# A change to a kernel

A Trainium2 kernel in raw Bass. Each change is traced through the code before it is run; then its result is given, and at the end why.

## The inputs

From the reference program:

~~~python
D_MODEL = 1024
BATCH = 1
SEQ = 256
DEPTH = 2
CTX_LEN = 256
GRID_W = 64
N_HEADS = 8
N_KV_HEADS = 2
HEAD_DIM = 64
ATTN_W = N_HEADS * HEAD_DIM
KV_W = N_KV_HEADS * HEAD_DIM
CONV_W = D_MODEL - ATTN_W
MIX_W = ATTN_W + CONV_W
IN_W = ATTN_W + 2 * KV_W + 2 * CONV_W
CONV_K = 31
D_FF = 2816
N_EXPERTS = 8
TOP_K = 2
Q_BLOCK = 128
ROPE_THETA = 10000.0
EPS = 1e-6
kernel_name = "hybrid_attn_conformer_moe_prefix_dit"
_drawn_inputs = setup_inputs
def setup_inputs(seed: int = 0) -> dict:
    key = jax.random.key(seed)
    ks = jax.random.split(key, 32)
    f32 = jnp.float32
    n_dense = (DEPTH + 1) // 2
    n_moe = DEPTH // 2
    def nrm(k, shape, scale):
        return jax.random.normal(k, shape, f32) * scale
    return dict(
        x=nrm(ks[0], (BATCH, SEQ, D_MODEL), 1.0),
        c=nrm(ks[1], (BATCH, D_MODEL), 1.0),
        ctx=nrm(ks[2], (BATCH, CTX_LEN, D_MODEL), 1.0),
        c_ctx=nrm(ks[3], (D_MODEL,), 1.0),
        w_ada=nrm(ks[4], (DEPTH, D_MODEL, 6 * D_MODEL), D_MODEL ** -0.5),
        b_ada=nrm(ks[5], (DEPTH, 6 * D_MODEL), 0.01),
        norm1_g=1.0 + nrm(ks[6], (DEPTH, D_MODEL), 0.01),
        w_in=nrm(ks[7], (DEPTH, D_MODEL, IN_W), D_MODEL ** -0.5),
        q_norm_g=1.0 + nrm(ks[8], (DEPTH, HEAD_DIM), 0.01),
        k_norm_g=1.0 + nrm(ks[9], (DEPTH, HEAD_DIM), 0.01),
        dw_w=nrm(ks[10], (DEPTH, CONV_K, CONV_W), CONV_K ** -0.5),
        dw_b=nrm(ks[11], (DEPTH, CONV_W), 0.01),
        conv_ln_g=1.0 + nrm(ks[12], (DEPTH, CONV_W), 0.01),
        conv_ln_b=nrm(ks[13], (DEPTH, CONV_W), 0.01),
        w_out=nrm(ks[14], (DEPTH, MIX_W, D_MODEL), MIX_W ** -0.5),
        norm2_g=1.0 + nrm(ks[15], (DEPTH, D_MODEL), 0.01),
        ffn_w1=nrm(ks[16], (n_dense, D_MODEL, D_FF), D_MODEL ** -0.5),
        ffn_w3=nrm(ks[17], (n_dense, D_MODEL, D_FF), D_MODEL ** -0.5),
        ffn_w2=nrm(ks[18], (n_dense, D_FF, D_MODEL), D_FF ** -0.5),
        router_w=nrm(ks[19], (n_moe, D_MODEL, N_EXPERTS), D_MODEL ** -0.5),
        router_b=nrm(ks[20], (n_moe, N_EXPERTS), 0.01),
        exp_w1=nrm(ks[21], (n_moe, N_EXPERTS, D_MODEL, D_FF), D_MODEL ** -0.5),
        exp_w3=nrm(ks[22], (n_moe, N_EXPERTS, D_MODEL, D_FF), D_MODEL ** -0.5),
        exp_w2=nrm(ks[23], (n_moe, N_EXPERTS, D_FF, D_MODEL), D_FF ** -0.5),
        final_g=1.0 + nrm(ks[24], (D_MODEL,), 0.01),
    )
def setup_inputs(seed=0):
    import zlib
    import numpy as np
    out = dict(_drawn_inputs(seed))
    spreads = {}
    factors = {'norm1_g': 8.0,
     'q_norm_g': 8.0,
     'k_norm_g': 8.0,
     'dw_b': 8.0,
     'conv_ln_g': 4.259,
     'conv_ln_b': 5.171,
     'router_b': 30.343,
     'final_g': 32.361,
     'norm2_g': 3.202}
    for name, (base, spread) in spreads.items():
        noise = np.random.default_rng([zlib.crc32(name.encode()), seed]).standard_normal(out[name].shape)
        drawn = base * np.exp(spread * noise) if base else spread * noise
        out[name] = __import__('jax').numpy.asarray(drawn.astype(out[name].dtype))
    for name, factor in factors.items():
        out[name] = (out[name] * factor).astype(out[name].dtype)
    return out
~~~

## The kernel

This version passes the check below. Parts that the changes do not touch are left out, as marked.

~~~python
from contextlib import ExitStack
import concourse.bass as bass
from concourse import mybir
ALU = mybir.AluOpType
ACT = mybir.ActivationFunctionType
F32 = mybir.dt.float32
F32R = mybir.dt.float32r
AX = mybir.AxisListType.X
P = 128
D = 1024
KT = D // P
S = 256
# ... lines 13 to 21 left out
NE = 8
EPS = 1e-6
C = 128
ROUNDS = -(-S // C)
BIG = 1000.0
# ... lines 27 to 40 left out
HIS = 5
CH = 6
TILES = [4, 4, 4, 4, 4, 2]
# ... lines 44 to 64 left out
H_UNIT, Y_UNIT, UNITS = unit_numbers()
CONSTS = ["ident", "mean_d", "mean_head", "mean_conv", "rot", "halves", "before", "ones"]
COS = len(CONSTS) * P
SIN = COS + S
IOTA = SIN + S
REV = IOTA + ROUNDS * C
NCONST = REV + NE
def backbone(nc, t, out):
    with ExitStack() as ctx:
        def sb(name, cols, rows=P):
            return ctx.enter_context(nc.sbuf_tensor(name, [rows, cols], F32))
        def sem(name):
            return ctx.enter_context(nc.semaphore(name))
# ... lines 78 to 84 left out
        xT = sb("xT", KT * TT)
        hT_base = nc.sbuf_base
        hT = sb("hT", KT * TT)
        hT_r = view("hT_halves", KT * TT, hT_base, 0)
        scr_base = nc.sbuf_base
        scr = sb("scratch", 8192)
        scr_r = view("scratch_halves", 8192, scr_base, 0)
        con = sb("constants", NCONST)
        vec1 = sb("vec1", 120)
# ... lines 94 to 100 left out
        rw = sb("router_w", KT * NE)
        rb = sb("router_b", NE)
        att = sb("softmax_stats", 4 * 32)
        rt = sb("router_state", 2 * 80)
        posm = sb("slot_of_token", 2 * NE)
        comb = sb("gate_of_token", 2 * NE)
        gate_col = sb("gate_of_slot", 2)
        small = sb("mask_of_token", 2 * NE)
        eps = sb("eps", 1)
        spare = sb("spare", 8)
        most = ctx.enter_context(nc.sbuf_tensor("most_tokens_of_an_expert", [P, 1], mybir.dt.int32))
        bank = [ctx.enter_context(nc.psum_tensor(f"bank{i}", [P, 512], F32)) for i in range(8)]
        xv = xT[:, :].rearrange("p (c t) -> p c t", c=KT)
        hv = hT[:, :].rearrange("p (c t) -> p c t", c=KT)
        xtok = hT[:, :].rearrange("p (n d) -> p n d", n=4)
        def const(name):
            i = CONSTS.index(name) * P
            return con[:, i:i + P]
        ident = const("ident")
# ... lines 120 to 127 left out
        assert o + 1792 + 4 * P <= 8192
        acc = [ring[:, TAIL + i * 512:TAIL + (i + 1) * 512] for i in range(NC)]
        tmpB = [ring[:, TAIL + 2048 + i * 512:TAIL + 2560 + i * 512] for i in range(2)]
# ... lines 131 to 139 stand in the diff
        xg_hi = [hT_r[:, i * 2048:i * 2048 + 1024].rearrange("p (k t) -> p k t", k=KT) for i in range(2)]
        xg_lo = [hT_r[:, i * 2048 + 1024:i * 2048 + 2048].rearrange("p (k t) -> p k t", k=KT) for i in range(2)]
        xT_r = view("xT_halves", KT * TT, xT_base, 0)
        sel = [xT[:, i * TT + S:(i + 1) * TT].rearrange("p (n t) -> p n t", n=2) for i in range(2)]
        selT = [xT_r[0:C, (2 + i) * TT + S:(3 + i) * TT] for i in range(2)]
# ... lines 145 to 148 left out
        def lo_unit(v):
# ... lines 150 to 156 stand in the diff
        mods = [mod[:, l * 96:(l + 1) * 96].rearrange("p (m v) -> p m v", v=2) for l in range(2)]
        gains = [[gain[:, (2 * l + i) * 16:(2 * l + i + 1) * 16].rearrange("p (m v) -> p m v", v=2)
# ... lines 159 to 171 left out
        L = [{n: sem(f"{n}_{l}") for n in names} | once for l in range(2)]
        const_in, rows_in, x_in, vec_in = sem("const_in"), sem("rows_in"), sem("x_in"), sem("vec_in")
        vec_mm, vec_ready, xt_mm, xt_ready, silu_ready = (
            sem("vec_mm"), sem("vec_ready"), sem("xt_mm"), sem("xt_ready"), sem("silu_ready"))
        f_mm, f_silu, a_ready, y_mm, x2 = sem("f_mm"), sem("f_silu"), sem("a_ready"), sem("y_mm"), sem("x2")
        hi_ready, lo_ready, y_part = sem("hi_ready"), sem("lo_ready"), sem("y_part")
# ... lines 178 to 191 stand in the diff
        dve_chain = sem("dve_chain")
        most_ready = sem("most_ready")
        eps_ready = sem("eps_ready")
# ... lines 195 to 197 left out
        def slot(n, k, w, at=0, halves=False):
# ... lines 199 to 246 left out
        last = {}
# ... lines 248 to 282 left out
        def tap_order(l):
# ... lines 284 to 287 left out
            done, steps = [0] * NC, []
# ... lines 289 to 293 left out
            assert all(d in (0, TAPS) for d in done)
            return steps
        TAP_STEPS = [4 * TAPS, 3 * TAPS]
# ... lines 297 to 315 stand in the diff
            sp.dma_start(rows[0:48, 0:P], t["b_ada"][0].rearrange("(a p) -> a p", p=P)).then_inc(rows_in, 16)
            sp.dma_start(rows[48:96, 0:P], t["b_ada"][1].rearrange("(a p) -> a p", p=P)).then_inc(rows_in, 16)
            sp.dma_start(rows[96:104, 0:P], t["c"].rearrange("b (a p) -> (b a) p", p=P)).then_inc(rows_in, 16)
            sp.dma_start(rows[104:112, 0:P], t["c_ctx"].rearrange("(a p) -> a p", p=P)).then_inc(rows_in, 16)
            sp.dma_start(rows[112:120, 0:P], t["final_g"].rearrange("(a p) -> a p", p=P)).then_inc(rows_in, 16)
# ... lines 321 to 339 left out
            def expert_weights(r):
# ... lines 341 to 357 left out
                for g in range(NG):
                    first(g)
# ... lines 360 to 370 stand in the diff
            pe.wait_ge(const_in, 16)
            pe.wait_ge(rows_in, 16 * 12)
            pe.transpose(bank[7][:, 0:120], rows[0:120, 0:P], ident[0:120, 0:120])
# ... lines 374 to 402 left out
            def norm_stat(sq, src, k, T):
                pe.wait_ge(sq, k + 1)
                for b in range(T // P):
                    i = mm(bank[4][32 * b:32 * b + 32, 0:P], const("mean_d")[:, 0:32], src[:, k, b * P:(b + 1) * P],
                           start=(k == 0), stop=(k == KT - 1))
                if k == KT - 1:
                    i.then_inc(norm_mm, 1)
            def norm_broadcast(number, T, ps=bank[5]):
                pe.wait_ge(norm_inv, number)
                for b in range(T // P):
                    i = mm(ps[:, b * P:(b + 1) * P], ident[0:T // 4, 32 * b:32 * b + 1].to_broadcast([T // 4, P]),
                           rstd[0:T // 4, 0:P], start=True, stop=True)
                i.then_inc(norm_spread, 1)
            for l in range(2):
# ... lines 417 to 466 left out
                for i_ in range(7):
                    if i_ < 5:
                        j = QK_ORDER[i_]
                        T = TQ if j < 4 else TT
# ... lines 471 to 610 left out
                    out_tile(j, range(NC, KT)).then_inc(m["wo_mm"], 1)
# ... lines 612 to 614 left out
                    out_tile(j, range(KT)).then_inc(m["wo_mm"], 1)
# ... lines 616 to 623 left out
                if l == 0:
# ... lines 625 to 668 left out
                    for d in range(KT):
                        second_row(NF - 1, d).then_inc(y_mm, 1)
                        if d < 4:
# ... lines 672 to 726 stand in the diff
                    pe.wait_ge(a_tok, NG * r + g + 1)
                    for q in range(TILES[g % CH]):
                        i = pe.transpose(bank[6][:, q * C:(q + 1) * C], act_tok[:, q * P:(q + 1) * P], ident)
                    i.then_inc(a_mm, 1)
                def unit_first(g, m, part):
# ... lines 732 to 736 left out
                    ps = bank[2 * (g % 2) + m][0:C, 0:TILES[j] * P]
                    pe.wait_ge(unit_lo, v + 1)
                    for q in range(kk):
# ... lines 740 to 742 left out
                        i = mm(ps, xg_hi[e % 2][:, k, :], lo[:, q, :], start=False, stop=(k == KT - 1))
                    i.then_inc(unit_done, 1)
                def second(g):
# ... lines 746 to 755 stand in the diff
                        pe.wait_ge(unit_lo, v + 1)
                        for i_ in range(2):
                            q = 2 * part + i_
                            a, z = j == 0 and q == 0, j == CH - 1 and q == 1
                            for d in range(2):
                                ps = bank[4 + d][0:C, :]
                                cols = slice(d * 512, (d + 1) * 512)
                                mm(ps, aT_hi[:, q, :], hi[:, i_, cols], start=a, stop=False)
# ... lines 764 to 772 stand in the diff
                        for part in range(halves(j)):
# ... lines 774 to 787 stand in the diff
                                gather(e + 1, r, 1)
                            if e < NE - 1 and at == (4, 0):
                                slots_of_tokens(e + 1, r)
                            unit_first(g, m, part)
                    if g:
# ... lines 793 to 810 stand in the diff
            act.dma_start(xtok[:, 0:2, :], t["x"][0].rearrange("(n p) d -> p n d", p=P)).then_inc(x_in, 16)
# ... lines 812 to 821 left out
            def root_table(i):
                f(spare[0:1, i:i + 1], eps[0:1, 0:1], ACT.Sqrt)
            def norm_root(number, T, done, ps=bank[4]):
                act.wait_ge(norm_mm, number)
                f(rstd[0:T // 4, 0:P], ps[0:T // 4, 0:P], ACT.Sqrt, bias=eps[0:T // 4, 0:1]).then_inc(done, 1)
# ... lines 827 to 833 left out
            def modulation_rows(l, b):
# ... lines 835 to 838 left out
                f(mrow[turn % 2], bank[6][:, :], ACT.Copy).then_inc(mod_row, 1)
            for c in range(KT):
# ... lines 841 to 847 stand in the diff
                        i = f(h, h, ACT.Identity, bias=mods[l][:, 24 * which + c, sg:sg + 1],
                              scale=gains[l][which][:, c, sg:sg + 1])
# ... lines 850 to 867 left out
            def split_hi(v, end=UNITS):
                if v < end:
                    if v >= HIS:
                        act.wait_ge(unit_done, v - HIS + 1)
                    act.wait_ge(unit_in[v % RAW], 16 * (v // RAW + 1))
                    f(hi_unit(v), raw_unit(v), ACT.Copy).then_inc(unit_hi, 1)
            for l in range(2):
# ... lines 875 to 902 left out
                for st in range(6):
                    if st < 5:
                        T = TQ if QK_ORDER[st] < 4 else TT
# ... lines 906 to 964 left out
                for c in range(NC):
                    act.wait_ge(m["ln_scaled"], c + 1)
                    f(hv[:, NC + c, 0:TQ], acc[c][:, 0:TQ], ACT.Silu,
                      bias=vec2[:, 48 + 4 * l + c:49 + 4 * l + c],
                      scale=vec2[:, 40 + 4 * l + c:41 + 4 * l + c]).then_inc(m["mix_ready"], 1)
# ... lines 970 to 974 left out
                for c in range(KT):
                    act.wait_ge(m["x1"], ns * (c + 1))
                    f(sq2[:, c, 0:TQ], xv[:, c, 0:TQ], ACT.Square).then_inc(m["sq2"], 1)
# ... lines 978 to 980 left out
                act.wait_ge(m["ln_scaled"], NC)
# ... lines 982 to 987 stand in the diff
                        if n == NF - 1:
# ... lines 989 to 998 left out
                        second_halves(n)
# ... lines 1000 to 1012 stand in the diff
                    f(selT[e % 2], bank[7][0:C, 0:S], ACT.Copy)
                    f(gate_col[:, e % 2:e % 2 + 1], bank[7][0:C, S:S + 1], ACT.Copy).then_inc(misc_free, 1)
                def gated(g):
                    act.wait_ge(unit_done, UNITS * r + H_UNIT[g, 1, 0])
                    n = TILES[g % CH] * P
                    f(act_tok[:, 0:n], bank[2 * (g % 2)][0:C, 0:n], ACT.Silu).then_inc(a_silu, 1)
                def turned(g):
                    act.wait_ge(a_mm, NG * r + g + 1)
# ... lines 1021 to 1047 stand in the diff
                                gathered(e + 1, 0)
                            if e < NE - 1 and at == (3, 3):
# ... lines 1050 to 1052 left out
                            split_hi(UNITS * r + H_UNIT[g, m, part] + HIS - 1, UNITS * (r + 1))
                    if g:
# ... lines 1055 to 1071 stand in the diff
            def link(ins):
                chain[0] += 1
                ins.then_inc(dve_chain, 1)
                dve.wait_ge(dve_chain, chain[0])
            ts, tt, stt = dve.tensor_scalar, dve.tensor_tensor, dve.scalar_tensor_tensor
# ... lines 1077 to 1083 left out
            def norm_invert(number, T):
                dve.reciprocal(rstd[0:T // 4, 0:P], rstd[0:T // 4, 0:P]).then_inc(norm_inv, 1)
                dve.wait_ge(norm_spread, number)
            def scale(c, T, done):
# ... lines 1088 to 1120 left out
            for l in range(2):
# ... lines 1122 to 1176 left out
                for st in range(6):
                    if st < 5:
                        j = QK_ORDER[st]
                        T = TQ if j < 4 else TT
# ... lines 1181 to 1185 left out
                    if at >= 0:
                        j = QK_ORDER[at]
                        T = TQ if j < 4 else TT
# ... lines 1189 to 1244 left out
                dve.wait_ge(m["x1"], ns * KT)
                dve.wait_ge(m["root"], 8)
                norm_invert(3 * l + 3, TQ)
# ... lines 1248 to 1253 stand in the diff
                if l == 0:
# ... lines 1255 to 1269 left out
                    for c in range(KT):
                        dve.wait_ge(y_mm, c + 1)
# ... lines 1272 to 1319 stand in the diff
                        dve.wait_ge(misc_mm, gather_step(e - 2, r) + 3 if e >= 2 else gather_step(NE - 2 + e, r - 1) + 3)
                    iota = con[:, IOTA + r * C:IOTA + (r + 1) * C]
                    for n in range(2):
                        i = ts(sel[e % 2][:, n, :], iota, pv[:, e, n:n + 1], None, ALU.is_equal)
                    i.then_inc(sel_ready, 1)
# ... lines 1325 to 1331 stand in the diff
                    dve.wait_ge(unit_done, UNITS * r + H_UNIT[g, 1, halves(g % CH) - 1] + 1)
                    n = TILES[g % CH] * P
                    tt(act_tok[:, 0:n], act_tok[:, 0:n], bank[2 * (g % 2) + 1][0:C, 0:n], ALU.mult).then_inc(a_tok, 1)
                def turned(g):
                    dve.wait_ge(a_thi, NG * r + g + 1)
# ... lines 1337 to 1358 stand in the diff
                        for part in range(halves(j)):
                            at = (j, m * halves(j) + part)
# ... lines 1361 to 1373 stand in the diff
                                gathered(e + 1, 0)
                            if e < NE - 1 and at == (3, 3):
                                gathered(e + 1, 1)
                            split_lo(UNITS * r + H_UNIT[g, m, part] + HIS - 2, UNITS * (r + 1))
# ... lines 1378 to 1402 stand in the diff
    m = {
        "ident": np.eye(P),
# ... lines 1405 to 1417 left out
    cols = [np.asarray(m[n], np.float32) for n in CONSTS]
# ... lines 1419 to 1421 left out
    return np.ascontiguousarray(np.concatenate(cols, axis=1), dtype=np.float32)
# ... lines 1423 to 1440 left out
~~~

## The check

Each version is built for the chip and then run in the instruction-level simulator with its race detector on. The run must end, and the outputs must be finite and agree with the reference within bounds. A version can fail by a data race, a semaphore race, a deadlock, NaN or inf, wrong values, a read of memory that it has not written, or a refusal by the build. The simulator fills memory that was never written with NaN and refuses most reads of bytes that still belong to an earlier tile.

## Change 1, to the kernel above

~~~diff
--- before.py
+++ after.py
@@ -131,9 +131,12 @@
         aT = [scr[:, i * 512:(i + 1) * 512] for i in range(16)] + \
              [ring[:, TAIL + i * 512:TAIL + (i + 1) * 512] for i in range(6)]
         h2tok = scr[:, 0:2048].rearrange("p (n d) -> p n d", n=2)
-        fT = scr[:, 2048:4096].rearrange("p (c t) -> p c t", c=KT)
+        ftok = scr[:, 2048:4096].rearrange("p (n h d) -> p n h d", n=2, h=2)
+        gate_b = xv[:, 0:4, 0:S]
+        final_b = xv[:, 4:8, 0:S]
         y_hi = scr_r[0:C, 4096:5120]
         y_lo = scr_r[0:C, 5120:6144]
+        y_tok = scr[0:C, 5120:6144]
         act_tok = scr[0:C, 6144:6656]
         aT_hi = scr_r[:, 6656:7168].rearrange("p (q t) -> p q t", q=4)
         aT_lo = scr_r[:, 7168:7680].rearrange("p (q t) -> p q t", q=4)
@@ -150,7 +153,6 @@
             return lo_r[v % RAW][:, :]
         def hi_unit(v):
             return hi_r[v % HIS][:, :]
-        otok = xT[:, :].rearrange("p (n d) -> p n d", n=4)
         prob = tmpA + [ring[:, OFF[1] + 4096 + i * 512:OFF[1] + 4608 + i * 512] for i in range(2)]
         probT = tmpB + [ring[:, OFF[1] + 5120 + i * 512:OFF[1] + 5632 + i * 512] for i in range(2)]
         sq2 = scr[:, 0:KT * TT].rearrange("p (c t) -> p c t", c=KT)
@@ -178,14 +180,15 @@
         tok_mm, tok_ready, lg_mm, dm_ready, ed_ready, mask_ready, pos_mm, pos_ready = (
             sem(n) for n in ["tok_mm", "tok_ready", "lg_mm", "dm_ready", "ed_ready", "mask_ready",
                              "pos_mm", "pos_ready"])
+        h2_late, gate_ready, final_in = sem("h2_late"), sem("gate_ready"), sem("final_in")
         unit_in = [sem(f"unit_in_{i}") for i in range(RAW)]
         unit_hi, unit_lo, unit_done = sem("unit_hi"), sem("unit_lo"), sem("unit_done")
         sel_ready, misc_mm, misc_hi, misc_free = (
             sem(n) for n in ["sel_ready", "misc_mm", "misc_hi", "misc_free"])
         a_silu, a_tok, a_mm, a_thi, a_tlo = (sem(n) for n in ["a_silu", "a_tok", "a_mm", "a_thi", "a_tlo"])
-        yh_ready, y_ready = sem("yh_ready"), sem("y_ready")
-        xf, sqf, rootf, outn, ot_mm, ot_ready, stored = (
-            sem(n) for n in ["xf", "sqf", "rootf", "outn", "ot_mm", "ot_ready", "stored"])
+        yt_ready, yh_ready, y_ready = sem("yt_ready"), sem("yh_ready"), sem("y_ready")
+        xf, sqf, sumf, rootf, invf, outn, stored = (
+            sem(n) for n in ["xf", "sqf", "sumf", "rootf", "invf", "outn", "stored"])
         norm_mm, norm_inv, norm_spread = once["norm_mm"], once["norm_inv"], once["norm_spread"]
         mod_mm, mod_row, mod_t, mod_done = sem("mod_mm"), sem("mod_row"), sem("mod_t"), sem("mod_done")
         filled = [sem(f"slot_filled_{s}") for s in range(SLOTS)]
@@ -297,19 +300,28 @@
         TAPS_IN = [1, 5, 5, 5, 5, 5, 5]
         segs = [[0, 1], [0]]
         STEPS = 7 * NE
+        FIRST = 6
         def gather_step(e, r):
-            return STEPS * r + (7 * e - 4 if e else 0)
+            return STEPS * r + (FIRST if e + r else 0) + (7 * e - 4 if e else 0)
         def scatter_step(e, r):
-            return STEPS * r + (7 * e + 6 if e < NE - 1 else STEPS - 4)
+            return STEPS * r + FIRST + (7 * e + 6 if e < NE - 1 else STEPS - 4)
+        def gather_bank(e, half):
+            return 6 if e == 0 and half else 7
+        def scatter_bank(e, pr):
+            return [7, 6, 0, 1][pr] if e == NE - 1 else 7
         pv = posm[:, 0:2 * NE].rearrange("p (e n) -> p e n", n=2)
         cv = comb[:, 0:2 * NE].rearrange("p (e n) -> p e n", n=2)
-        def rounds(eng, body):
+        def rounds(eng, body, end):
+            assert ROUNDS == 2
             body(0)
             eng.wait_ge(most_ready, 1)
             n = eng.value_load(most[0:1, 0:1], min_val=0, max_val=S)
-            for r in range(1, ROUNDS):
-                with eng.If(n > r * C):
-                    body(r)
+            with eng.If(n > C):
+                end(0, False)
+                body(1)
+                end(1, True)
+            with eng.Else():
+                end(0, True)
         block = ctx.enter_context(nc.Block())
         @block.sync
         def _(sp):
@@ -360,11 +372,15 @@
                     if g:
                         second(g - 1)
                 second(NG - 1)
-            rounds(sp, expert_weights)
-            for n in range(2):
-                sp.wait_ge(ot_ready, 2 * n + 2)
-                sp.dma_start(out[0, n * P:(n + 1) * P, :], otok[:, 2 + n, :]).then_inc(stored, 16)
-            sp.wait_ge(stored, 32)
+            def rows_stored(r, last):
+                if last:
+                    for n in range(2):
+                        for half in range(2):
+                            sp.wait_ge(outn, 2 * n + half + 1)
+                            sp.dma_start(out[0, n * P:(n + 1) * P, half * 512:(half + 1) * 512],
+                                         ftok[:, n, half, :]).then_inc(stored, 16)
+            rounds(sp, expert_weights, rows_stored)
+            sp.wait_ge(stored, 64)
         @block.tensor
         def _(pe):
             mm = pe.matmul
@@ -672,55 +688,69 @@
                             second_row(NF - 2, d + 4)
                     for d in range(KT):
                         norm_stat(L[1]["sq1"], hv, d, TT)
-            pe.wait_ge(L[1]["h2_ready"], KT)
+            pe.wait_ge(rows_in, 16 * 12)
+            pe.wait_ge(vec_in, 16 * 10)
+            for k in range(KT):
+                if k < 6:
+                    pe.wait_ge(L[1]["h2_ready"], k + 1)
+                else:
+                    pe.wait_ge(h2_late, k - 5)
+                for n in range(2):
+                    i = mm(bank[4 + 2 * n][:, 0:NE], hv[:, k, n * P:(n + 1) * P],
+                           rw[:, k * NE:(k + 1) * NE], start=(k == 0), stop=(k == KT - 1))
+            i.then_inc(lg_mm, 1)
             for b in range(4):
                 for c in range(4):
                     k = (b % 2) * 4 + c
                     i = pe.transpose(bank[b][:, c * P:(c + 1) * P],
                                      hv[:, k, (b // 2) * P:(b // 2 + 1) * P], ident)
                 i.then_inc(tok_mm, 1)
-            pe.wait_ge(rows_in, 16 * 12)
-            pe.wait_ge(vec_in, 16 * 10)
-            for n in range(2):
-                for k in range(KT):
-                    i = mm(bank[4][:, n * NE:(n + 1) * NE], hv[:, k, n * P:(n + 1) * P],
-                           rw[:, k * NE:(k + 1) * NE], start=(k == 0), stop=(k == KT - 1))
-            i.then_inc(lg_mm, 1)
             pe.wait_ge(mask_ready, 1)
             mask = [small[:, 0:NE], small[:, NE:2 * NE]]
             mm(bank[5][:, 0:NE], const("before"), mask[0], start=True, stop=True)
             mm(bank[5][:, NE:2 * NE], const("before"), mask[1], start=True, stop=False)
-            mm(bank[5][:, NE:2 * NE], const("ones"), mask[0], start=False, stop=True)
-            mm(bank[5][:, 2 * NE:3 * NE], const("ones"), mask[0], start=True, stop=False)
-            mm(bank[5][:, 2 * NE:3 * NE], const("ones"), mask[1], start=False, stop=True).then_inc(pos_mm, 1)
+            mm(bank[5][:, NE:2 * NE], const("ones"), mask[0], start=False, stop=True).then_inc(pos_mm, 1)
+            mm(bank[4][:, 0:NE], const("ones"), mask[0], start=True, stop=False)
+            mm(bank[4][:, 0:NE], const("ones"), mask[1], start=False, stop=True).then_inc(pos_mm, 1)
             pe.wait_ge(tok_ready, 4)
             pe.wait_ge(pos_ready, 1)
             def gather(e, r, half):
-                step = gather_step(e, r) + half
                 pe.wait_ge(sel_ready, NE * r + e + 1)
-                pe.wait_ge(misc_free, step)
+                pe.wait_ge(misc_free, gather_step(e, r) + (half if e else 0))
                 for c in range(4):
                     k = half * 4 + c
                     for n in range(2):
-                        i = mm(bank[7][:, c * C:(c + 1) * C], h2tok[:, n, k * P:(k + 1) * P],
+                        i = mm(bank[gather_bank(e, half)][:, c * C:(c + 1) * C], h2tok[:, n, k * P:(k + 1) * P],
                                sel[e % 2][:, n, :], start=(n == 0), stop=(n == 1))
                 i.then_inc(misc_mm, 1)
             def slots_of_tokens(e, r):
                 pe.wait_ge(misc_free, gather_step(e, r) + 2)
+                pe.wait_ge(gate_ready, 1)
                 for n in range(2):
                     pe.transpose(bank[7][0:C, n * P:(n + 1) * P], sel[e % 2][:, n, :], ident)
                 for n in range(2):
                     i = mm(bank[7][0:C, S:S + 1], sel[e % 2][:, n, :], cv[:, e, n:n + 1], start=(n == 0), stop=(n == 1))
                 i.then_inc(misc_mm, 1)
             def scatter(e, r, pr):
-                step = scatter_step(e, r) + pr
-                pe.wait_ge(y_ready, 2 * (NE * r + e + 1))
-                pe.wait_ge(misc_free, step - 1 if e == NE - 1 and pr else step)
-                ps = bank[7 - pr % 2 if e == NE - 1 else 7]
-                for c in range(2):
-                    k = 2 * pr + c
-                    mm(ps[:, c * S:(c + 1) * S], y_hi[:, k * P:(k + 1) * P], selT[e % 2], start=True, stop=False)
-                    i = mm(ps[:, c * S:(c + 1) * S], y_lo[:, k * P:(k + 1) * P], selT[e % 2], start=False, stop=True)
+                half, n = divmod(pr, 2)
+                pe.wait_ge(y_ready, 2 * (NE * r + e) + half + 1)
+                pe.wait_ge(misc_free, scatter_step(e, r) + (pr if e < NE - 1 else 0))
+                ps = bank[scatter_bank(e, pr)][:, :]
+                to = selT[e % 2][:, n * P:(n + 1) * P]
+                mm(ps, to, y_hi[:, half * 512:(half + 1) * 512], start=True, stop=False)
+                mm(ps, to, y_lo[:, half * 512:(half + 1) * 512], start=False, stop=True).then_inc(misc_mm, 1)
+            def residual_rows(pr):
+                half, n = divmod(pr, 2)
+                pe.wait_ge(L[1]["x1"], KT)
+                pe.wait_ge(misc_free, 3 + pr)
+                for c in range(4):
+                    i = pe.transpose(bank[7][:, c * P:(c + 1) * P], xv[:, 4 * half + c, n * P:(n + 1) * P], ident)
+                i.then_inc(misc_mm, 1)
+            def gate_rows(half):
+                pe.wait_ge(misc_free, 7 + half)
+                for c in range(4):
+                    i = mm(bank[7][:, c * P:(c + 1) * P],
+                           mods[1][:, 40 + 4 * half + c, 0:1].to_broadcast([P, P]), ident, start=True, stop=True)
                 i.then_inc(misc_mm, 1)
             def experts(r):
                 def turn(g):
@@ -746,10 +776,12 @@
                     e, j = divmod(g, CH)
                     pe.wait_ge(a_tlo, NG * r + g + 1)
                     if j == 0 and NE * r + e:
-                        pe.wait_ge(y_ready, 2 * (NE * r + e))
+                        pe.wait_ge(yt_ready, 2 * (NE * r + e))
                     for part in range(halves(j)):
-                        if j == 0 and e and part == 0:
-                            scatter(e - 1, r, 1)
+                        if j == 0 and part == 1:
+                            rows_at(e, 1)
+                        if e + r == 0 and j == 1:
+                            gate_rows(part)
                         v = UNITS * r + Y_UNIT[g, part]
                         hi = hi_unit(v).rearrange("p (q n) -> p q n", q=2)
                         lo = lo_unit(v).rearrange("p (q n) -> p q n", q=2)
@@ -764,9 +796,13 @@
                                 mm(ps, aT_lo[:, q, :], hi[:, i_, cols], start=False, stop=False)
                                 i = mm(ps, aT_hi[:, q, :], lo[:, i_, cols], start=False, stop=z)
                         i.then_inc(unit_done, 1)
+                def rows_at(e, pr):
+                    if e:
+                        scatter(e - 1, r, pr)
+                    elif r == 0:
+                        residual_rows(pr)
                 gather(0, r, 0)
                 gather(0, r, 1)
-                slots_of_tokens(0, r)
                 for g in range(NG):
                     e, j = divmod(g, CH)
                     for m in range(2):
@@ -774,14 +810,16 @@
                             at = (j, m * halves(j) + part)
                             if at[1] == 0 and g:
                                 turn(g - 1)
-                            if at == (0, 0):
-                                pe.wait_ge(misc_free, gather_step(e, r) + 2)
-                            if e and at == (1, 2):
-                                scatter(e - 1, r, 0)
-                            if e and at == (2, 0):
-                                scatter(e - 1, r, 2)
-                            if e and at == (2, 2):
-                                scatter(e - 1, r, 3)
+                            if at in [(0, 0), (0, 1)]:
+                                pe.wait_ge(misc_free, gather_step(e, r) + 1 + at[1])
+                            if at == (0, 2) and e == 0:
+                                slots_of_tokens(0, r)
+                            if at == (1, 3):
+                                rows_at(e, 0)
+                            if at == (2, 1):
+                                rows_at(e, 2)
+                            if at == (2, 3):
+                                rows_at(e, 3)
                             if e < NE - 1 and at == (3, 0):
                                 gather(e + 1, r, 0)
                             if e < NE - 1 and at == (3, 2):
@@ -793,18 +831,10 @@
                         second(g - 1)
                 turn(NG - 1)
                 second(NG - 1)
+            def last_scatter(r, last):
                 for pr in range(4):
                     scatter(NE - 1, r, pr)
-            rounds(pe, experts)
-            for k in range(KT):
-                norm_stat(sqf, hv, k, S)
-            norm_broadcast(7, S)
-            pe.wait_ge(outn, KT)
-            for b in range(4):
-                for c in range(4):
-                    k = (b % 2) * 4 + c
-                    i = pe.transpose(bank[b][:, c * P:(c + 1) * P], hv[:, k, (b // 2) * P:(b // 2 + 1) * P], ident)
-                i.then_inc(ot_mm, 1)
+            rounds(pe, experts, last_scatter)
         @block.scalar
         def _(act):
             act.dma_start(con[:, :], t["constants"]).then_inc(const_in, 16)
@@ -841,7 +871,7 @@
                 act.wait_ge(xt_mm, c + 1)
                 f(xv[:, c, :], bank[c % 2][:, :], ACT.Copy).then_inc(xt_ready, 1)
             def shift(m, l, which, done, ready):
-                for c in range(KT):
+                for c in range(6 if which and l else KT):
                     act.wait_ge(m[done], c + 1)
                     for sg in ([0, 1] if which == 0 else segs[l]):
                         h = hv[:, c, sg * S:(sg + 1) * S]
@@ -982,6 +1012,9 @@
                 norm_root(3 * l + 3, TQ, m["root"])
                 if l == 0:
                     act.wait_ge(mod_mm, 4 * 5 + 2)
+                else:
+                    act.wait_ge(m["wo_mm"], KT)
+                    split_hi(3)
                 shift(m, l, 1, "scaled2", "h2_ready")
                 if l == 0:
                     for n in range(NF):
@@ -1000,13 +1033,16 @@
             for b in range(4):
                 act.wait_ge(tok_mm, b + 1)
                 f(scr[:, b * 512:(b + 1) * 512], bank[b][:, :], ACT.Copy).then_inc(tok_ready, 1)
-            for n in range(2):
-                act.wait_ge(dm_ready, n + 1)
-                f(rt[:, 80 * n + 74:80 * n + 75], rt[:, 80 * n + 73:80 * n + 74], ACT.Exp).then_inc(ed_ready, 1)
+            act.wait_ge(dm_ready, 1)
+            f(rt[:, 122:124], rt[:, 120:122], ACT.Exp).then_inc(ed_ready, 1)
+            def rows_out(e, r):
+                for d in range(2):
+                    act.wait_ge(yt_ready, 2 * (NE * r + e) + d + 1)
+                    f(y_hi[:, d * 512:(d + 1) * 512], y_tok[:, d * 512:(d + 1) * 512], ACT.Copy).then_inc(yh_ready, 1)
             def experts(r):
                 def gathered(e, half):
                     act.wait_ge(misc_mm, gather_step(e, r) + half + 1)
-                    f(xg_hi[e % 2][:, 4 * half:4 * half + 4, :], bank[7][:, :].rearrange("p (k t) -> p k t", k=4),
+                    f(xg_hi[e % 2][:, 4 * half:4 * half + 4, :], bank[gather_bank(e, half)][:, :].rearrange("p (k t) -> p k t", k=4),
                       ACT.Copy).then_inc(misc_hi, 1)
                 def slots(e):
                     act.wait_ge(misc_mm, gather_step(e, r) + 3)
@@ -1021,27 +1057,25 @@
                     n = TILES[g % CH]
                     f(aT_hi[:, 0:n, :], bank[6][:, 0:n * C].rearrange("p (q t) -> p q t", q=n),
                       ACT.Copy).then_inc(a_thi, 1)
-                def rows_out(e):
-                    act.wait_ge(unit_done, UNITS * r + Y_UNIT[CH * e + CH - 1, 0] + 1)
-                    if e == 0:
-                        act.wait_ge(misc_free, gather_step(0, r) + 3)
-                    for d in range(2):
-                        f(y_hi[:, d * 512:(d + 1) * 512], bank[4 + d][0:C, :], ACT.Copy,
-                          scale=gate_col[:, e % 2:e % 2 + 1]).then_inc(yh_ready, 1)
-                for v in range(3 if r == 0 else 0, HIS - 1):
+                for v in range(0 if r else HIS - 1, HIS - 1):
                     split_hi(UNITS * r + v, UNITS * (r + 1))
                 gathered(0, 0)
                 gathered(0, 1)
-                slots(0)
                 for g in range(NG):
                     e, j = divmod(g, CH)
                     for m in range(2):
                         for part in range(halves(j)):
                             at = (j, m * halves(j) + part)
-                            if e and at == (1, 0):
-                                rows_out(e - 1)
                             if g and at[1] == 1:
                                 turned(g - 1)
+                            if e and at == (1, 1):
+                                rows_out(e - 1, r)
+                            if e == 0 and at == (0, 2):
+                                slots(0)
+                            if e + r == 0 and at == (3, 0):
+                                act.wait_ge(misc_mm, 7)
+                                act.dma_start(final_b, t["final_g"].rearrange("(a c t) -> a c t", a=1, c=4)
+                                              .to_broadcast([P, 4, S])).then_inc(final_in, 16)
                             if m == 1 and part == 0:
                                 gated(g)
                             if e < NE - 1 and at == (3, 1):
@@ -1055,17 +1089,20 @@
                         for part in range(halves((g - 1) % CH)):
                             split_hi(UNITS * r + Y_UNIT[g - 1, part] + HIS - 1, UNITS * (r + 1))
                 turned(NG - 1)
-                rows_out(NE - 1)
-            rounds(act, experts)
-            root_table(4)
-            for c in range(KT):
-                act.wait_ge(xf, c + 1)
-                f(hv[:, c, 0:S], xv[:, c, 0:S], ACT.Square).then_inc(sqf, 1)
-            norm_root(7, S, rootf)
-            for b in range(4):
-                act.wait_ge(ot_mm, b + 1)
-                f(otok[:, 2 + b // 2, (b % 2) * 512:(b % 2 + 1) * 512], bank[b][:, :],
-                  ACT.Copy).then_inc(ot_ready, 1)
+            def last_rows(r, last):
+                root_table(4 + r)
+                rows_out(NE - 1, r)
+                if last:
+                    for pr in range(4):
+                        half, n = divmod(pr, 2)
+                        act.wait_ge(xf, pr + 1)
+                        f(hT[:, pr * 512:(pr + 1) * 512], ftok[:, n, half, :], ACT.Square,
+                          accum_out=att[:, 2 * n + half:2 * n + half + 1]).then_inc(sqf, 1)
+                    for n in range(2):
+                        act.wait_ge(sumf, n + 1)
+                        f(att[:, 6 + n:7 + n], att[:, 4 + n:5 + n], ACT.Sqrt, bias=eps[:, 0:1],
+                          scale=1 / D).then_inc(rootf, 1)
+            rounds(act, experts, last_rows)
         @block.vector
         def _(dve):
             chain = [0]
@@ -1248,6 +1285,11 @@
                 for c in range(KT + 2):
                     if c < KT:
                         scale(c, TQ, m["scaled2"])
+                    if l == 1 and c >= KT:
+                        dve.wait_ge(m["scaled2"], c - 1)
+                        h = hv[:, c - 2, 0:TQ]
+                        ts(h, h, gains[1][1][:, c - 2, 0:1], mods[1][:, 24 + c - 2, 0:1],
+                           ALU.mult, ALU.add).then_inc(h2_late, 1)
                     if l == 0 and c >= 2:
                         dve.wait_ge(hi_ready, h_count(c - 2))
                         tt(h_lo[c - 2], hv[:, c - 2, :], h_hi[c - 2].bitcast(F32), ALU.subtract).then_inc(lo_ready, 1)
@@ -1272,48 +1314,68 @@
                         for sg in (0, 1):
                             residual(bank[(c + 4) % 8], 0, c, 40, sg, x2)
                     dve.wait_ge(x2, 2 * KT)
-            dve.wait_ge(tok_mm, 4)
-            dve.memset(scr[:, 2048:4096], 0.0)
-            dve.memset(posm[:, :], BIG)
-            link(dve.memset(comb[:, :], 0.0))
-            rev = con[:, REV:REV + NE]
+            def per_token(i):
+                return rt[:, 112 + 2 * i:114 + 2 * i]
+            def spread(a):
+                return a.rearrange("p (n v) -> p n v", v=1).to_broadcast([P, 2, NE])
+            def both(a):
+                return a.rearrange("p (v e) -> p v e", v=1).to_broadcast([P, 2, NE])
+            lg, r1, s1, lg2, r2, s2, t1 = (rt[:, 16 * i:16 * i + 16].rearrange("p (n e) -> p n e", n=2)
+                                           for i in range(7))
+            m1, q1, m2, q2, dm, ed, den, g1, g2 = (per_token(i) for i in range(9))
+            rev = both(con[:, REV:REV + NE])
+            masks = small[:, 0:2 * NE].rearrange("p (n e) -> p n e", n=2)
+            counts = bank[5][:, 0:2 * NE].rearrange("p (n e) -> p n e", n=2)
             dve.wait_ge(lg_mm, 1)
             for n in range(2):
-                b = 80 * n
-                lg, r1, s1, lg2, r2, s2, t1 = (rt[:, b + 8 * i:b + 8 * i + 8] for i in range(7))
-                m1, q1, m2, q2, dm, ed, den, g1, g2 = (rt[:, b + i:b + i + 1] for i in (64, 65, 66, 67, 73, 74, 75, 76, 77))
-                link(tt(lg, bank[4][:, n * NE:(n + 1) * NE], rb[:, :], ALU.add))
-                link(dve.reduce_max(m1, lg, AX))
-                link(stt(out=r1, in0=lg, scalar=m1, in1=rev, op0=ALU.is_equal, op1=ALU.mult))
-                link(dve.reduce_max(q1, r1, AX))
-                link(ts(s1, r1, q1, None, ALU.is_equal))
-                link(stt(out=lg2, in0=s1, scalar=-3e38, in1=lg, op0=ALU.mult, op1=ALU.add))
-                link(dve.reduce_max(m2, lg2, AX))
-                link(stt(out=r2, in0=lg2, scalar=m2, in1=rev, op0=ALU.is_equal, op1=ALU.mult))
-                link(dve.reduce_max(q2, r2, AX))
-                link(ts(s2, r2, q2, None, ALU.is_equal))
-                tt(dm, m2, m1, ALU.subtract).then_inc(dm_ready, 1)
-                i = tt(small[:, n * NE:(n + 1) * NE], s1, s2, ALU.add)
-                if n == 1:
-                    i.then_inc(mask_ready, 1)
-                dve.wait_ge(ed_ready, n + 1)
+                link(tt(lg[:, n, :], bank[4 + 2 * n][:, 0:NE], rb[:, :], ALU.add))
+            link(dve.reduce_max(m1, lg, AX))
+            link(tt(r1, lg, spread(m1), ALU.is_equal))
+            link(tt(r1, r1, rev, ALU.mult))
+            link(dve.reduce_max(q1, r1, AX))
+            link(tt(s1, r1, spread(q1), ALU.is_equal))
+            link(stt(out=lg2, in0=s1, scalar=-3e38, in1=lg, op0=ALU.mult, op1=ALU.add))
+            link(dve.reduce_max(m2, lg2, AX))
+            link(tt(r2, lg2, spread(m2), ALU.is_equal))
+            link(tt(r2, r2, rev, ALU.mult))
+            link(dve.reduce_max(q2, r2, AX))
+            link(tt(s2, r2, spread(q2), ALU.is_equal))
+            tt(masks, s1, s2, ALU.add).then_inc(mask_ready, 1)
+            tt(dm, m2, m1, ALU.subtract).then_inc(dm_ready, 1)
+            dve.wait_ge(mask_ready, 1)
+            link(ts(lg2, masks, -BIG, BIG, ALU.mult, ALU.add))
+            dve.wait_ge(pos_mm, 1)
+            tt(pv.rearrange("p e n -> p n e"), counts, lg2, ALU.add).then_inc(pos_ready, 1)
+            dve.wait_ge(pos_ready, 1)
+            def gates():
+                dve.wait_ge(ed_ready, 1)
                 link(ts(den, ed, 1.0, None, ALU.add))
                 link(dve.reciprocal(g1, den))
                 link(tt(g2, ed, g1, ALU.mult))
-                link(ts(t1, s1, g1, None, ALU.mult))
-                link(stt(out=cv[:, 0:NE, n], in0=s2, scalar=g2, in1=t1, op0=ALU.mult, op1=ALU.add))
-            dve.wait_ge(mask_ready, 1)
-            dve.wait_ge(pos_mm, 1)
-            link(dve.reduce_max(rt[:, 78:79], bank[5][:, 2 * NE:3 * NE], AX))
-            dve.tensor_copy(most[:, :], rt[:, 78:79]).then_inc(most_ready, 1)
-            for n in range(2):
-                far = rt[:, 80 * n:80 * n + 8]
-                link(ts(far, small[:, n * NE:(n + 1) * NE], -BIG, BIG, ALU.mult, ALU.add))
-                i = tt(pv[:, 0:NE, n], bank[5][:, n * NE:(n + 1) * NE], far, ALU.add)
-                if n == 0:
-                    link(i)
-            i.then_inc(pos_ready, 1)
-            dve.wait_ge(pos_ready, 1)
+                link(tt(t1, s1, spread(g1), ALU.mult))
+                link(tt(r2, s2, spread(g2), ALU.mult))
+                tt(cv.rearrange("p e n -> p n e"), r2, t1, ALU.add).then_inc(gate_ready, 1)
+            def fullest():
+                dve.wait_ge(pos_mm, 2)
+                link(dve.reduce_max(den[:, 0:1], bank[4][:, 0:NE], AX))
+                dve.tensor_copy(most[:, :], den[:, 0:1]).then_inc(most_ready, 1)
+            def rows_scaled(e, r):
+                dve.wait_ge(unit_done, UNITS * r + Y_UNIT[CH * e + CH - 1, 0] + 1)
+                dve.wait_ge(misc_free, gather_step(e, r) + 3)
+                for d in range(2):
+                    stt(out=y_tok[:, d * 512:(d + 1) * 512].rearrange("p (a t) -> p a t", a=2),
+                        in0=bank[4 + d][0:C, :].rearrange("p (a t) -> p a t", a=2), scalar=gate_col[:, e % 2:e % 2 + 1],
+                        in1=gate_b[0:C, 2 * d:2 * d + 2, :], op0=ALU.mult, op1=ALU.mult).then_inc(yt_ready, 1)
+            def rows_rest(e, r):
+                for d in range(2):
+                    dve.wait_ge(yh_ready, 2 * (NE * r + e) + d + 1)
+                    cols = slice(d * 512, (d + 1) * 512)
+                    tt(y_lo[:, cols], y_tok[:, cols], y_hi[:, cols].bitcast(F32), ALU.subtract).then_inc(y_ready, 1)
+            def add(e, r, pr, done):
+                half, n = divmod(pr, 2)
+                dve.wait_ge(misc_mm, scatter_step(e, r) + pr + 1)
+                dst = ftok[:, n, half, :]
+                tt(dst, dst, bank[scatter_bank(e, pr)][:, :], ALU.add).then_inc(done, 1)
             def experts(r):
                 def select(e):
                     if NE * r + e >= 2:
@@ -1325,7 +1387,7 @@
                 def gathered(e, half):
                     dve.wait_ge(misc_hi, 2 * (NE * r + e) + half + 1)
                     ks = slice(4 * half, 4 * half + 4)
-                    tt(xg_lo[e % 2][:, ks, :], bank[7][:, :].rearrange("p (k t) -> p k t", k=4),
+                    tt(xg_lo[e % 2][:, ks, :], bank[gather_bank(e, half)][:, :].rearrange("p (k t) -> p k t", k=4),
                        xg_hi[e % 2][:, ks, :].bitcast(F32), ALU.subtract).then_inc(misc_free, 1)
                 def gated(g):
                     dve.wait_ge(a_silu, NG * r + g + 1)
@@ -1337,22 +1399,26 @@
                     n = TILES[g % CH]
                     tt(aT_lo[:, 0:n, :], bank[6][:, 0:n * C].rearrange("p (q t) -> p q t", q=n),
                        aT_hi[:, 0:n, :].bitcast(F32), ALU.subtract).then_inc(a_tlo, 1)
-                def rows_out(e):
-                    for d in range(2):
-                        dve.wait_ge(yh_ready, 2 * (NE * r + e) + d + 1)
-                        cols = slice(d * 512, (d + 1) * 512)
-                        stt(out=y_lo[:, cols], in0=bank[4 + d][0:C, :], scalar=gate_col[:, e % 2:e % 2 + 1],
-                            in1=y_hi[:, cols].bitcast(F32), op0=ALU.mult, op1=ALU.subtract).then_inc(y_ready, 1)
-                def add(e, pr):
-                    dve.wait_ge(misc_mm, scatter_step(e, r) + pr + 1)
-                    dst = fT[:, 2 * pr:2 * pr + 2, :]
-                    ps = bank[7 - pr % 2 if e == NE - 1 else 7]
-                    tt(dst, dst, ps[:, :].rearrange("p (c t) -> p c t", c=2), ALU.add).then_inc(misc_free, 1)
+                def rows_at(e, pr):
+                    half, n = divmod(pr, 2)
+                    if e:
+                        add(e - 1, r, pr, misc_free)
+                    elif r == 0:
+                        dve.wait_ge(misc_mm, 3 + pr + 1)
+                        dve.tensor_copy(ftok[:, n, half, :], bank[7][:, :]).then_inc(misc_free, 1)
+                def gate_rows(half):
+                    dve.wait_ge(misc_mm, 7 + half + 1)
+                    dve.tensor_copy(gate_b[:, 2 * half:2 * half + 2, :],
+                                    bank[7][:, :].rearrange("p (a t) -> p a t", a=2)).then_inc(misc_free, 1)
                 select(0)
+                if r == 0:
+                    gates()
                 for v in range(3 if r == 0 else 0, HIS - 2):
                     split_lo(UNITS * r + v, UNITS * (r + 1))
                 gathered(0, 0)
                 gathered(0, 1)
+                if r == 0:
+                    fullest()
                 for g in range(NG):
                     e, j = divmod(g, CH)
                     for m in range(2):
@@ -1361,13 +1427,15 @@
                             if g and at[1] == 1:
                                 turned(g - 1)
                             if e and at == (1, 1):
-                                rows_out(e - 1)
-                            if e and at == (1, 3):
-                                add(e - 1, 0)
-                            if e and at == (2, 1):
-                                add(e - 1, 2)
-                            if e and at == (2, 3):
-                                add(e - 1, 3)
+                                rows_scaled(e - 1, r)
+                            if e and at == (1, 2):
+                                rows_rest(e - 1, r)
+                            if at == (2, 0):
+                                rows_at(e, 1)
+                            if at == (2, 2):
+                                rows_at(e, 2)
+                            if e + r == 0 and at == (3, 0):
+                                gate_rows(1)
                             if e < NE - 1 and at == (2, 2):
                                 select(e + 1)
                             if e < NE - 1 and at == (3, 1):
@@ -1378,25 +1446,42 @@
                     gated(g)
                     if g:
                         for part in range(halves((g - 1) % CH)):
-                            if e and j == 1 and part == 1:
-                                add(e - 1, 1)
+                            if j == 1 and part == 0:
+                                rows_at(e, 0)
+                            if j == 2 and part == 0:
+                                rows_at(e, 3)
+                            if e + r == 0 and j == 2 and part == 1:
+                                gate_rows(0)
                             split_lo(UNITS * r + Y_UNIT[g - 1, part] + HIS - 2, UNITS * (r + 1))
                 turned(NG - 1)
-                rows_out(NE - 1)
+            def last_rows(r, last):
+                rows_scaled(NE - 1, r)
+                rows_rest(NE - 1, r)
                 for pr in range(4):
-                    add(NE - 1, pr)
-                dve.wait_ge(misc_free, STEPS * (r + 1))
-            rounds(dve, experts)
-            for c in range(KT):
-                x = xv[:, c, 0:S]
-                stt(out=x, in0=fT[:, c, :], scalar=mods[1][:, 40 + c, 0:1], in1=x,
-                    op0=ALU.mult, op1=ALU.add).then_inc(xf, 1)
-            dve.wait_ge(xf, KT)
-            dve.wait_ge(rootf, 1)
-            norm_invert(7, S)
-            for c in range(KT):
-                stt(out=hv[:, c, 0:S], in0=xv[:, c, 0:S], scalar=vec1[:, 112 + c:113 + c], in1=bank[5][:, 0:S],
-                    op0=ALU.mult, op1=ALU.mult).then_inc(outn, 1)
+                    add(NE - 1, r, pr, xf if last else misc_free)
+                if last:
+                    def sum_of_squares(n):
+                        dve.wait_ge(sqf, 3 + n)
+                        tt(att[:, 4 + n:5 + n], att[:, 2 * n:2 * n + 1], att[:, 2 * n + 1:2 * n + 2],
+                           ALU.add).then_inc(sumf, 1)
+                    def inverse(n):
+                        dve.wait_ge(rootf, n + 1)
+                        dve.reciprocal(att[:, 8 + n:9 + n], att[:, 6 + n:7 + n]).then_inc(invf, 1)
+                    def rows_normalised(n):
+                        dve.wait_ge(invf, n + 1)
+                        for half in range(2):
+                            row = ftok[:, n, half, :].rearrange("p (a t) -> p a t", a=2)
+                            stt(out=row, in0=row, scalar=att[:, 8 + n:9 + n], in1=final_b[:, 2 * half:2 * half + 2, :],
+                                op0=ALU.mult, op1=ALU.mult).then_inc(outn, 1)
+                    sum_of_squares(0)
+                    inverse(0)
+                    sum_of_squares(1)
+                    dve.wait_ge(xf, 4)
+                    dve.wait_ge(final_in, 16)
+                    rows_normalised(0)
+                    inverse(1)
+                    rows_normalised(1)
+            rounds(dve, experts, last_rows)
 def tables():
     import numpy as np
     i = np.arange(P)
~~~

### Trace

**Step 1. The hunks in order.**
- Views: `fT` becomes token-major `ftok` (scr 2048:4096). `gate_b`/`final_b` lie over `xv` chunks 0-3/4-7, cols 0:S. `y_tok` shares bytes with `y_lo`. `otok` goes.
- Semaphores `h2_late, gate_ready, final_in, yt_ready, sumf, invf` are added; `ot_mm, ot_ready` go.
- `FIRST = 6` shifts steps; `gather_bank`, `scatter_bank`; `rounds` gets If/Else with `end`.
- SP: four stores, `stored` 64.
- PE: logits per k into banks 4 and 6, counts in banks 5 and 4, row-form scatter, `residual_rows`, `gate_rows`, final transposes gone.
- - ACT: `shift` with `which` = 1 covers 6 chunks in layer 1, `split_hi(3)` early, one Exp, `rows_out` from `y_tok`, `final_g` DMA, square sums with `accum_out`.
- DVE: two late shifts, router on [P,2,8], `gates`, `fullest`, `rows_scaled`, `rows_rest`, row normalisation.

**Step 2. Does the misc count agree between PE, ACT and DVE?**
PE, round 0, e=0: gathers give `misc_mm` 1 and 2, slots at (0,2) give 3, and `rows_at(0,0)` at (1,3) gives 4. `second(0)` part 1 gives 5, (2,1) gives 6, (2,3) gives 7, and `second(1)` calls `gate_rows` for 8 and 9.
DVE waits for 4 at the end of g=1, 5 at (2,0), 6 at (2,2), 7 and 8 at the end of g=2, and 9 at (3,0). These match `3 + pr + 1` and `7 + half + 1`.
`gather_step(1,0)` = 6+3 = 9. `scatter_step(0,0)` = 12 follows gathers 10, 11 and slots 12; `gather_step(2,0)` = 16.
For e=7, `gather_step` is 51 and `scatter_step(6)` is 54 to 58; e=7 scatters take 59 to 62. `gather_step(0,1)` = 56+6 = 62. Round 1 has no residual steps, and `gather_step(1,1)` = 65. All agree.

**Step 3. Can `misc_free` be met by mixed increments?**
ACT increments it only in `slots`. PE issues slots after `gather_step + 2`, and the next misc operation waits for +3 or more, so its ACT and DVE increments are serial. The e=7 scatters wait only for 58, and their consumers are all DVE adds in order.

**Step 4. Does any engine block in a circle?**
At (1,1) for e≥1, ACT's `rows_out` waits for `yt_ready`. DVE reaches `rows_scaled` after `turned`, which needs `a_thi`, and ACT issues that before `rows_out`. `rows_scaled` needs the unit of `second(6e-1)`, issued at the end of PE's g=6e.
`rows_rest` at (1,2) needs `yh_ready`, and PE's scatter at (1,3) needs `y_ready`. `second(6e)` part 1 needs the DVE add at j==1, part 0, which stands before that trip's `split_lo`; the lo units PE needs by then are three ahead. DVE's wait at (2,2) needs PE at (2,1), past units already split. No cycle appears.

**Step 5. PSUM banks.**
Bank 6 holds logits for n=1, read by DVE before `select(0)`, and `gather(0,0,1)` waits for `sel_ready`. `turn(0)` writes bank 6 after PE's wait for +2 at (0,1).
Is chunk half 0 enough at (0,0)? The unit's k range lies in left-out lines; `stop=(k == KT - 1)` fits part 0 on k 0..3, and PE waits for +1 then +2.
Bank 4's `ones` counts follow `mask_ready`, after DVE read the logits. `fullest` reads bank 4 before DVE's `turned(0)`, which `second(0)` needs through `a_tlo`.
Bank 5's two groups are sequential: the second `start=True` clears has_written bits, not data, as the Trainium skill's PSUM page says, and the first group is complete.
Final scatters use 7, 6, 0, 1: bank 6 is free by `a_tlo` 48 in `second(47)`, and banks 0 and 1 by `a_tok` 47 in `turn(46)`. Round 1 reuses them after `misc_free` 62, and banks 4/5 after `yt_ready` 16.

**Step 6. Shared bytes of y.**
`rows_scaled(e)` overwrites the bytes that scatter(e-1) read as `y_lo`. DVE has passed all four adds of e-1, each behind `misc_mm`, before it. `rows_rest` subtracts in place at equal addresses, after `yh_ready` shows ACT read that half. `gate_col` is ready by `gather_step + 3`; its next write in that parity comes behind the following expert's steps.

**Step 7. xT reuse.**
`residual_rows` waits for `x1` KT. `gate_rows` writes `gate_b` after `misc_mm` 8, with all residual transposes (4..7) done. The `final_g` DMA waits for 7, and chunks 4-7 were last read at 6 and 7. `sel` and `selT` sit in cols S:TT, so there is no overlap. DVE waits for `final_in` 16.
Does `rows_scaled(0)` see landed `gate_b`? Its `unit_done` wait follows PE's wait for `misc_free` 9, so the same-engine read is ordered by semaphore.
The matmul with a broadcast `mods` column against `ident` gives mod[n] in every row, chunk order 40+4·half+c, matching `gate_b[:, 2*d:2*d+2]`.

**Step 8. ftok.**
Every block is first written by the residual copies, so dropping the memset leaves no unwritten bytes. pr maps to (half, n) alike in scatter, add and copy. Old `sq2` bytes there were read by norm matmuls before `h2_ready`. Each add follows the earlier one through `misc_free`, then PE, then `misc_mm`.

**Step 9. Layer 1 shift.**
DVE c=8 waits `scaled2` 7 and handles chunk 6; c=9 handles chunk 7, with the gain and mod columns ACT used. PE waits for `h2_ready` 1..6, then `h2_late` 1, 2. The transposes follow on the same queue.
`split_hi(3)` waits for `unit_in[3]`; SP's conditions and the place of `hi_r[3]` are in left-out lines. The added `wo_mm` KT wait covers the output weights. The loop `range(HIS-1, HIS-1)` is empty for r=0, so unit 3 is split once.

**Step 10. Router.**
`rt` columns reach 130 of 160. All of `posm` is written by the `pv` add, and all of `comb` by `gates`, so the removed memsets leave no gap; PE waits for `gate_ready` before reading `cv`. `lg2` is reused after its reader was linked. Each `tt` has at most one PSUM input. Gates are 1/(1+ed) and ed/(1+ed), as before. Exp reads 120:122 and writes 122:124, which are `dm` and `ed`.

**Step 11. The tail.**
Squares go to hT cols 0:2048, the xg of even experts, last read in e=6. `sqf` 3 means pr 0 and 2 are done, so row block 0 is complete; 4 completes block 1. DVE waits `sqf` 4 before writing `ftok` in place. `sumf`, `rootf`, `invf` chain without the Python `link` counter, so two branches do not disturb it. `outn` order n, half matches SP; four stores give 64 in either branch. `misc_free` is not counted when last, and nothing later waits on it.
Does `eng.Else()` exist on an engine? The printed lines do not show it used before; the Trainium skill does not say. `accum_out` is taken to overwrite.

**Step 12. Weighing.**
No fault was found. What remains is unseen: `hi_r[3]` and SP's waits, the Else form, and `accum_out`. The riskiest new access is `rows_scaled` over `y_lo`'s bytes, closed by `dve.wait_ge(misc_mm, scatter_step(e, r) + pr + 1)` in `add`. The forecast is a pass.

Verdict before the run: it passes the check (chance of passing: 80 in 100).

### Result

The version passed the check. It also gave the right result on a Trainium2 chip.

## Why change 1 passed

A near version failed with a data race:

~~~text
PsumBankConflict: PSUM bank conflict (core 0): DVE READ(bank5) and the earlier PE WRITE(bank5) both use PSUM bank 5, partitions 0-31, and nothing orders them: the earlier instruction is PE instruction #3434 and engine DVE is only synchronized with PE instructions through #3432.
Prior Instruction I-5242 :  PE Matmult out=[dt.float32@bank5_set+16:[[512, 128], [1, 8]]] in=[dt.float32@mask_of_token_set+8:[[16, 128], [1, 8]], dt.float32@constants_set+896:[[1800, 128], [1, 128]]] start_tensor_calc=False stop_tensor_calc=True tile_size=(128, 128) tile_position=(0, 0)  update:S[pos_mm]++1
[cut]
~~~

From that version to this one:

~~~diff
--- before.py
+++ after.py
@@ -711,6 +711,6 @@
             mm(bank[5][:, NE:2 * NE], const("before"), mask[1], start=True, stop=False)
             mm(bank[5][:, NE:2 * NE], const("ones"), mask[0], start=False, stop=True).then_inc(pos_mm, 1)
-            mm(bank[5][:, 2 * NE:3 * NE], const("ones"), mask[0], start=True, stop=False)
-            mm(bank[5][:, 2 * NE:3 * NE], const("ones"), mask[1], start=False, stop=True).then_inc(pos_mm, 1)
+            mm(bank[4][:, 0:NE], const("ones"), mask[0], start=True, stop=False)
+            mm(bank[4][:, 0:NE], const("ones"), mask[1], start=False, stop=True).then_inc(pos_mm, 1)
             pe.wait_ge(tok_ready, 4)
             pe.wait_ge(pos_ready, 1)
@@ -1358,5 +1358,5 @@
             def fullest():
                 dve.wait_ge(pos_mm, 2)
-                link(dve.reduce_max(den[:, 0:1], bank[5][:, 2 * NE:3 * NE], AX))
+                link(dve.reduce_max(den[:, 0:1], bank[4][:, 0:NE], AX))
                 dve.tensor_copy(most[:, :], den[:, 0:1]).then_inc(most_ready, 1)
             def rows_scaled(e, r):
~~~

The easiest place to break is the router's split of `pos_mm` into two increments. DVE starts on the slot counts after `dve.wait_ge(pos_mm, 1)`, reading `counts` in bank 5 while PE may still run the two `const("ones")` matmuls for `fullest`.

In the near version those two wrote `bank[5][:, 2 * NE:3 * NE]`. The message's PE write at `bank5_set+16`, carrying the second `pos_mm` increment, is #3434, and DVE was synchronized only through #3432. The columns are disjoint from the counts, but the PSUM page's rule works by bank and quadrant, and the message says the same of bank 5, partitions 0-31. The DVE side's line is not printed; it is likely the `tt` that reads `counts`.

Here the pair writes `bank[4][:, 0:NE]`, so PE makes no later write to bank 5 until `second(0)`. Bank 4 is safe on both sides: its logits are read by DVE before `mask_ready`, which PE waits for. `fullest` waits for `pos_mm` 2 and precedes DVE's `turned(0)`, whose `a_tlo` releases `second(0)`; that same wait protects the bank 5 counts.

This version also gave the right result on a chip. No chip run of the near version is shown, but the PSUM page reports such collisions as a hardware error.

The trace in hindsight. The forecast was right. Step 5 came closest: it ordered the bank 4 `ones` counts after the logit reads and put `fullest` before `second(0)`. It never asked whether DVE's bank 5 read after `pos_mm` 1 meets a later PE write, which is what the move to bank 4 prevents; its remark on bank 5's two groups covers only has_written bits and data.



Steps 5 and 9 leaned on left-out lines, for the chunk range of the first unit and for `hi_r[3]` with SP's waits. Step 11 guessed about `eng.Else()` and `accum_out`. The pass settles these for the simulator, and the chip run gave the right result.

To carry over. When one semaphore's increments are split so a reader can start after the first, check that every matmul issued after the first increment, the one with the second increment included, either writes a PSUM bank and quadrant the early reader does not touch, even at disjoint columns, or is ordered after that read, for instance by a PE wait.
